# A change to a kernel

A Trainium2 kernel in Tile for eight cores. Each change is traced through the code before it is run; then its result is given, and at the end why.

## The inputs

From the reference program:

~~~python
D_MODEL = 1024
BATCH = 1
SEQ = 1024
DEPTH = 1
CHUNK = 64
Q_BLOCK = 128
PLE_DIM = 256
GDN_HEADS = 4
GDN_DK = 128
GDN_DV = 128
GDN_CONV = 4
MLA_HEADS = 4
MLA_NOPE = 128
MLA_ROPE = 64
MLA_V = 128
MLA_Q_LORA = 384
MLA_KV_LORA = 256
ROPE_THETA = 10000.0
D_FF = 2816
FFN_CONV = 3
ALPHA = (2.0 * DEPTH) ** 0.25
BETA = (8.0 * DEPTH) ** -0.25
NORM_EPS = 1e-6
GDN_QK = GDN_HEADS * GDN_DK
GDN_VW = GDN_HEADS * GDN_DV
D_IN = 2 * GDN_QK + 2 * GDN_VW + 2 * GDN_HEADS + MLA_Q_LORA + MLA_KV_LORA + MLA_ROPE
D_MIX = GDN_VW + MLA_HEADS * MLA_V
kernel_name = "hybrid_gdn_mla_convffn_deepnorm"
_drawn_inputs = setup_float32
def setup_float32(seed: int = 0) -> dict:
    key = jax.random.key(0)
    ks = jax.random.split(key, 24)
    f32 = jnp.float32
    L = DEPTH
    def nrm(k, shape, scale):
        return jax.random.normal(k, shape, f32) * scale
    dt = jnp.exp(jax.random.uniform(ks[5], (L, GDN_HEADS), f32, math.log(1e-3), math.log(1e-1)))
    return {
        "x": nrm(ks[0], (BATCH, SEQ, D_MODEL), 1.0),
        "p": nrm(ks[1], (L, BATCH, SEQ, PLE_DIM), 1.0),
        "w_in": nrm(ks[2], (L, D_MODEL, D_IN), D_MODEL ** -0.5),
        "gdn_conv_w": nrm(ks[3], (L, GDN_CONV, 2 * GDN_QK + GDN_VW), GDN_CONV ** -0.5),
        "gdn_a_log": jnp.log(jax.random.uniform(ks[4], (L, GDN_HEADS), f32, 1.0, 16.0)),
        "gdn_dt_bias": dt + jnp.log(-jnp.expm1(-dt)),
        "gdn_norm_g": 1.0 + nrm(ks[6], (L, GDN_DV), 0.02),
        "mla_q_norm_g": 1.0 + nrm(ks[7], (L, MLA_Q_LORA), 0.02),
        "mla_w_q_up": nrm(ks[8], (L, MLA_Q_LORA, MLA_HEADS * (MLA_NOPE + MLA_ROPE)), MLA_Q_LORA ** -0.5),
        "mla_kv_norm_g": 1.0 + nrm(ks[9], (L, MLA_KV_LORA), 0.02),
        "mla_w_kv_up": nrm(ks[10], (L, MLA_KV_LORA, MLA_HEADS * (MLA_NOPE + MLA_V)), MLA_KV_LORA ** -0.5),
        "w_out": nrm(ks[11], (L, D_MIX, D_MODEL), BETA * D_MIX ** -0.5),
        "ln1_g": 1.0 + nrm(ks[12], (L, D_MODEL), 0.02),
        "ln1_b": nrm(ks[13], (L, D_MODEL), 0.02),
        "ffn_w_up": nrm(ks[14], (L, D_MODEL, 2 * D_FF), D_MODEL ** -0.5),
        "ffn_conv_w": nrm(ks[15], (L, FFN_CONV, 2 * D_FF), FFN_CONV ** -0.5),
        "ffn_conv_b": nrm(ks[16], (L, 2 * D_FF), 0.01),
        "ffn_w_down": nrm(ks[17], (L, D_FF, D_MODEL), BETA * D_FF ** -0.5),
        "ple_w_gate": nrm(ks[18], (L, D_MODEL, D_MODEL), D_MODEL ** -0.5),
        "ple_b_gate": nrm(ks[19], (L, D_MODEL), 0.01),
        "ple_w_proj": nrm(ks[20], (L, PLE_DIM, D_MODEL), BETA * PLE_DIM ** -0.5),
        "ln2_g": 1.0 + nrm(ks[21], (L, D_MODEL), 0.02),
        "ln2_b": nrm(ks[22], (L, D_MODEL), 0.02),
    }
def setup_float32(seed=0):
    import zlib
    import numpy as np
    out = dict(_drawn_inputs(seed))
    spreads = {}
    factors = {'gdn_a_log': 2.87,
     'gdn_norm_g': 39.16,
     'mla_q_norm_g': 8.0,
     'mla_kv_norm_g': 8.0,
     'ln1_g': 2.844,
     'ln1_b': 2.722,
     'ffn_conv_b': 8.0,
     'ple_b_gate': 200.0,
     'ln2_g': 20.707,
     'ln2_b': 21.331}
    for name, (base, spread) in spreads.items():
        noise = np.random.default_rng([zlib.crc32(name.encode()), seed]).standard_normal(out[name].shape)
        drawn = base * np.exp(spread * noise) if base else spread * noise
        out[name] = __import__('jax').numpy.asarray(drawn.astype(out[name].dtype))
    for name, factor in factors.items():
        out[name] = (out[name] * factor).astype(out[name].dtype)
    return out
def setup_inputs():
    return {k: jnp.asarray(v).astype(jnp.bfloat16) for k, v in setup_float32(0).items()}
~~~

## The kernel

This version passes the check below. Parts that the changes do not touch are left out, as marked.

~~~python
import ml_dtypes
import numpy as np
import concourse.bass as bass
from concourse import mybir
F32 = mybir.dt.float32
BF = mybir.dt.bfloat16
ALU = mybir.AluOpType
ACT = mybir.ActivationFunctionType
AX = mybir.AxisListType
RG = [list(range(8))]
ALPHA = 2.0**0.25
EPS = 1e-6
# ... lines 13 to 15 left out
KB = 1024
# ... lines 17 to 20 left out
def _tables():
# ... lines 22 to 35 left out
    ropet = np.concatenate([cos, sin], 1).astype(np.float32)
    ct = np.concatenate([cos, cos], 1).T.reshape(64, 8, 128).transpose(1, 0, 2)
    st = np.concatenate([-sin, sin], 1).T.reshape(64, 8, 128).transpose(1, 0, 2)
# ... lines 39 to 53 left out
class _Region:
    def __init__(self, pool, base, end):
        self.pool, self.at, self.end = pool, base, end
    def tile(self, shape, dtype, name, bufs=1):
        n = 4 if dtype == F32 else 2
        for d in shape[1:]:
            n *= d
        n = (n + 31) // 32 * 32
        off = self.at
        self.at += n * bufs
        assert self.at <= self.end, (name, self.at, self.end)
        return self.pool.tile(shape, dtype, name=name, offset=off, bufs=bufs), off
def kernel(tc, ins, outs):
    nc = tc.nc
    V, S, G, T = nc.vector, nc.scalar, nc.gpsimd, nc.tensor
    ins = {k: v[tuple(slice(None) for _ in v.shape)] for k, v in ins.items()}
    I = {k: v[0] for k, v in ins.items()}
    pid = nc.sync.partition_id()
    constb_h, ropet_h, ropef_h, mk_h, ind_h, sel_h = [nc.inline_tensor(a, name=f"tbl{i}") for i, a in enumerate(_tables())]
    sync_dep = mybir.DependencyInfo(mybir.DependencyClass.Sync, mybir.DependencyReason.DATA)
# ... lines 74 to 76 left out
    def mm(out, l, r, start, stop, **kw):
        return T.matmul(out, l, r, start=start, stop=stop, **kw)
    def bc(ap, axis, n):
        a = ap.unsqueeze(axis)
        sh = list(a.shape)
        sh[axis] = n
        return a.to_broadcast(sh)
    nosync = mybir.DependencyInfo(mybir.DependencyClass.NoSync, mybir.DependencyReason.DATA)
# ... lines 85 to 94 stand in the diff
    with tc.sbuf_pool(name="sb", bufs=1) as pool, tc.psum_pool(name="psA", bufs=4) as psA, tc.psum_pool(
        name="psB", bufs=1
    ) as psB:
        def bankA():
            return psA.tile([128, 512], F32, name="bankA")
        def bankB():
            return psB.tile([128, 512], F32, name="bankB", bufs=4, offset=0)
        def tbankA():
            return psA.tile([128, 8, 128], BF, name="tbankA", tag="bankA")
        def tbankB():
            return psB.tile([128, 8, 128], BF, name="tbankB", tag="bankB", bufs=4, offset=0)
        oA, oB = 0, 13 * KB
        oC = oB + 32 * KB
        oD = oC + 16 * KB
        oE = oD + 44160
        top = 212800
        RA = _Region(pool, oA, oB)
        A = lambda shape, dt, name: RA.tile(shape, dt, name)[0]
        x_t = A([128, 1024], BF, "x_t")
        cb = A([128, 9, 128], BF, "cb")
        sel = A([128, 9], F32, "sel")
        colsE = A([128, 48], F32, "colsE")
        colsF = A([128, 22], F32, "colsF")
# ... lines 118 to 121 left out
        ones = A([128, 128], BF, "ones")
        eps_c = A([128, 1], F32, "eps_c")
        hl128 = A([128, 1], F32, "hl128")
        ident = cb[:, 0, :]
        Uinc = cb[:, 1, :]
        at = lambda shape, dt, name, off: pool.tile(shape, dt, name=name, offset=off)
        WUP = [128, 8, 2, 256]
        w_out = at([128, 8, 1024], BF, "w_out", oB)
        w_pg = at([128, 8, 1024], BF, "w_pg", oB + 16 * KB)
        wup, wdn = [None] * 11, [None] * 11
# ... lines 132 to 149 stand in the diff
            _Region(pool, eG1, eG2),
            _Region(pool, eG2, eM),
            _Region(pool, eM, eC),
            _Region(pool, eC, top),
        )
        G1 = lambda shape, dt, name, bufs=1: R1.tile(shape, dt, name, bufs)[0]
        G2 = lambda shape, dt, name, bufs=1: R2.tile(shape, dt, name, bufs)[0]
        M = lambda shape, dt, name, bufs=1: RM.tile(shape, dt, name, bufs)[0]
        C = lambda shape, dt, name, bufs=1: RC.tile(shape, dt, name, bufs)[0]
        Q4 = [128, 4, 128]
# ... lines 160 to 169 stand in the diff
            ld(tl[:, :, t0 : t0 + b - a], I["w_in"][:, a:b].rearrange("(k p) n -> p k n", p=128))
        rowsE = M([48, 128], BF, "rowsE")
        rowsF = M([22, 128], BF, "rowsF")
# ... lines 173 to 192 stand in the diff
        G.dma_start(out=rowsF[0:3, :], in_=ins["mla_q_norm_g"].rearrange("o (c f) -> (o c) f", f=128))
        G.dma_start(out=rowsF[3:5, :], in_=ins["mla_kv_norm_g"].rearrange("o (c f) -> (o c) f", f=128))
        G.dma_start(out=rowsF[5:6, :], in_=ins["gdn_norm_g"])
        G.dma_start(out=rowsF[6:14, :], in_=ins["ln1_g"].rearrange("o (c f) -> (o c) f", f=128))
        G.dma_start(out=rowsF[14:22, :], in_=ins["ln1_b"].rearrange("o (c f) -> (o c) f", f=128))
        w_qu = M([128, 3, 768], BF, "w_qu")
        w_kv = M([128, 2, 1024], BF, "w_kv")
        p_t = M([128, 256], BF, "p_t")
        w_pp, oPP = RM.tile([128, 2, 1024], BF, "w_pp")
        ropef = M([64, 2, 128], F32, "ropef")
        ld(w_qu[:], I["mla_w_q_up"].rearrange("(k p) n -> p k n", p=128))
        ld(w_kv[:], I["mla_w_kv_up"].rearrange("(k p) n -> p k n", p=128))
        nc.sync.dma_start(out=ropef[:], in_=ropef_h[bass.ds(pid * 64, 64), :].rearrange("p (a b) -> p a b", b=128))
# ... lines 206 to 222 stand in the diff
            warm = bankB()
            for _ in range(n):
                mm(warm[:, 0:128], ones[:], ones[:], True, True)
        warmup(24)
        tb = tbankA()
        for k in range(8):
            T.transpose(tb[:, k, :], x_t[:, k * 128 : (k + 1) * 128], ident)
# ... lines 230 to 248 left out
        f512 = lambda name: pool.tile([128, 512], F32, name=name, tag="f512", offset=oF, bufs=3)
        oF = eG1 + 25 * KB
        def proj(base, wt, bank, grp, st):
            if grp[0] == 0:
                st["ps"] = bank()
            elif grp[0] == 3:
                st["ps"] = bank()
            ps = st["ps"]
            for d in grp:
                n = d % 3
                for k in range(8):
                    mm(ps[:, n * 131 : (n + 1) * 131], wt[:, k, d * 128 : (d + 1) * 128], xT[:, k, :], k == 0, k == 7)
            if grp[-1] == 2:
                V.tensor_copy(pT[:, base : base + 3, :].rearrange("p a b -> p (a b)"), ps[:, 0:393])
            if grp[-1] == 3:
                S.copy(pT[:, base + 3, :], ps[:, 0:131])
        def conv(base, bank, grp, st):
            if grp[0] == 0:
                st["cv"] = bank()
            cv = st["cv"]
            for d in grp:
                for j in range(4):
                    mm(cv[:, d * 128 : (d + 1) * 128], diag[:, base + d, j, :], pT[:, base + d, j : j + 128], j == 0, j == 3)
        def silu_into(dst, src):
            e1, l1 = f512("e1"), f512("l1")
            S.activation(e1[:], src, ACT.Exp, scale=-1.0)
            S.activation(l1[:], e1[:], ACT.Ln, bias=1.0)
            S.activation(e1[:], l1[:], ACT.Exp, scale=-1.0)
# ... lines 277 to 307 stand in the diff
        gB = G1([128, 2, 4, 128], BF, "gB")
# ... lines 309 to 350 stand in the diff
            mm(ps_c[:, 4:8], ones[:], ghl[:, n, :], n == 0, n == 1)
        cc = G1([128, 8], F32, "cc")
# ... lines 353 to 417 stand in the diff
            pg3 = ps_g[p][:, 0:256].rearrange("p (a b) -> p a b", b=128)
            NN[p] = at([128, 2, 2, 128], BF, f"NN{p}", oNN + p * 1024)
            V.tensor_tensor(GT[:, hs_, :], pg3, Eq[:, hs_, :], ALU.mult)
            V.tensor_tensor(NN[p][:, 0], pg3, El8[:, hs_, :], ALU.mult)
            V.tensor_tensor(NN[p][:, 1], GT[:, hs_, :], bc(cb[:, 3, :], 1, 2), ALU.mult)
            for l in range(4):
                G.tensor_tensor(CT[l][:, hs_, :], GT[:, hs_, :], bc(cb[:, 5 + l, :], 1, 2), ALU.mult)
# ... lines 425 to 430 left out
        def apply(p, left, rt_):
            ps = bankA()
            mm(ps[:], ident, f4(left), True, False)
            for d in range(2):
                mm(rg(ps, 0, d), left[:, 1, d, :], rt_(d), False, False)
                mm(rg(ps, 1, d), rt_(d), left[:, 1, d, :], False, d == 1)
            nx = newXX(p)
            cp(p, f4(nx), ps[:])
            return nx
        rhsu = G2([128, 4, 256], BF, "rhsu")
        kdq = G2([128, 4, 256], BF, "kdq")
        vT = G2(Q4, BF, "vT")
        qT = G2(Q4, BF, "qT")
        base = G2([128, 4, 256], BF, "base")
# ... lines 445 to 447 left out
        def f_vconv():
            conv(8, bankB, (0, 1, 2, 3), sv)
            silu_into(flat(vT), sv["cv"][:])
        def f_tbk():
# ... lines 452 to 454 left out
            V.tensor_tensor(rhsu[:, :, 0:128], tbk[:, 0:4, :], bc(ex[:, 0:4], 2, 128), ALU.mult)
            V.tensor_tensor(kdq[:, :, 0:128], tbk[:, 0:4, :], bc(ex[:, 8:12], 2, 128), ALU.mult)
        def f_r0():
            ps_r0 = bankB()
            for h in range(4):
                o = ps_r0[:, h * 128 : (h + 1) * 128]
# ... lines 461 to 467 stand in the diff
                T.transpose(tbv[:, h, :], vT[:, h, :], ident)
            V.tensor_tensor(rhsu[:, :, 128:256], tbv[:, 0:4, :], bc(sb[:], 2, 128), ALU.mult)
        def f_qconv():
            conv(0, bankB, (0, 1, 2, 3), sq_)
            silu_into(flat(qT), sq_["cv"][:])
            V.tensor_tensor(base[:, :, 128:256], qT[:], egr[:], ALU.mult)
            G.tensor_tensor(qsq[:], qT[:], qT[:], ALU.mult)
        def f_qk():
# ... lines 476 to 479 left out
        def f_qn():
# ... lines 481 to 485 left out
        cqh, oCqh = RM.tile([128, 384], BF, "cqh")
        cqT = M([128, 3, 128], BF, "cqT")
        wqs = M([128, 3, 4, 64], BF, "wqs")
        wkT = at([128, 8, 128], BF, "wkT", oHalo)
        qn = A(Q4, BF, "qn")
        rr = [None, None]
# ... lines 492 to 501 stand in the diff
                G.tensor_copy(wqs[:, k, :, 32:64], wv[:, k, :, 128:160])
            tbq = tbankB()
            for k in range(3):
                T.transpose(tbq[:, k, :], cqh[:, k * 128 : (k + 1) * 128], ident)
            V.tensor_tensor(cqT[:], tbq[:, 0:3, :], bc(colsF[:, 0:3], 2, 128), ALU.mult)
        def f_wkT():
# ... lines 508 to 512 left out
        def f_qnope():
# ... lines 514 to 518 left out
        def f_qrope(i):
            ps = bankB()
            for h in range(4):
                for k in range(3):
                    l = w_qu[:, k, h * 192 + 128 : h * 192 + 192] if i == 0 else wqs[:, k, h, :]
                    mm(ps[0:64, h * 128 : (h + 1) * 128], l, cqT[:, k, :], k == 0, k == 2)
            rr[i] = f512(f"rr{i}")[0:64, :].rearrange("p (a b) -> p a b", b=128)
            V.tensor_tensor(rr[i], ps[0:64, :].rearrange("p (a b) -> p a b", b=128), bc(ropef[:, i, :], 1, 4), ALU.mult)
            if i == 1:
                G.tensor_tensor(qr[0:64], rr[0], rr[1], ALU.add)
        def f_qa(l):
            ps = bankB()
# ... lines 531 to 560 stand in the diff
                mm(rg(ps, 0, d), NN[p][:, 1, d, :], NN[p][:, 0, d, :], True, True)
# ... lines 562 to 568 stand in the diff
                mm(ps[:, d * 128 : (d + 1) * 128], W2[p][:, 1, d, :], W2[p][:, 0, d, :], True, True)
# ... lines 570 to 595 stand in the diff
                mm(ps[:, d * 256 : (d + 1) * 256], XX[p][:, 1, d, :], rhsu[:, 2 * p + d, :], True, True)
# ... lines 597 to 633 stand in the diff
        mx = M([128, 4, 4], F32, "mx")
        ol = at([128, 4, 2, 128], BF, "ol", oEgr)
        def scores(h):
            sc = psB.tile([128, 1024], F32, name=f"sc{h % 2}", offset=(h % 2) * 4096)
            for n in range(2):
                o = sc[:, n * 512 : (n + 1) * 512]
                for l in range(2):
                    mm(o, qa[:, l, h, :], KV[:, n * 4 : n * 4 + 4, 256 + l * 128 : 384 + l * 128], l == 0, False)
                mm(o, qr[:, h, :], KR[:, n * 512 : (n + 1) * 512], False, True)
            V.reduce_max(mx[:, h, 0:1], sc[:], AX.X)
            V.tensor_scalar(mx[:, h, 1:2], mx[:, h, 0:1], -SC, None, ALU.mult)
            P = PTP[:, 4096 + (h % 2) * 1024 : 5120 + (h % 2) * 1024]
            S.activation(P, sc[:], ACT.Exp, bias=mx[:, h, 1:2], scale=SC, accum_out=mx[:, h, 2:3])
            V.reciprocal(mx[:, h, 3:4], mx[:, h, 2:3])
            V.tensor_scalar(P, P, mx[:, h, 3:4], None, ALU.mult)
# ... lines 649 to 657 left out
        def olat(h):
            ps = bankA()
            for l in range(2):
                for r in range(8):
                    mm(ps[:, l * 128 : (l + 1) * 128], KV[:, r, l * 128 : (l + 1) * 128], PT[:, h, r, :], r == 0, r == 7)
            V.tensor_tensor(ol[:, h], ps[:, 0:256].rearrange("p (a b) -> p a b", b=128), bc(colsF[:, 3:5], 2, 128), ALU.mult)
        def wvup(h):
            ps = bankA()
# ... lines 666 to 695 stand in the diff
        for h in range(4):
            mm(ps_o[:, h * 128 : (h + 1) * 128], kdq[:, h, 128:256], uu[:, h, :], h == 0, False, skip_group_check=True)
        for h in range(4):
            mm(
                ps_o[:, h * 128 : (h + 1) * 128],
                CTt[:, h, :],
# ... lines 702 to 738 left out
        for n in range(2):
            ps = bankB()
            for k in range(2):
                mm(ps[:], ptT[:, k, :], w_pp[:, k, n * 512 : (n + 1) * 512], k == 0, k == 1)
            S.copy(pp[:, n * 512 : (n + 1) * 512], ps[:])
        tb = tbankB()
        for n in range(2):
# ... lines 746 to 755 stand in the diff
        y1, oY1 = RL.tile([128, 1024], F32, "y1")
        bs = L([128, 2, 6], F32, "bs")
        mv = L([128, 4], F32, "mv")
        for n in range(2):
            ps = bankA()
# ... lines 761 to 770 left out
        for n in range(2):
            sl = slice(n * 512, (n + 1) * 512)
            V.tensor_scalar(xh[:, sl], y1[:, sl], mv[:, 0:1], mv[:, 3:4], ALU.subtract, ALU.mult)
        hW = L([128, 8, 130], BF, "hW")
        tb = tbankA()
        for k in range(8):
            T.transpose(tb[:, k, :], xh[:, k * 128 : (k + 1) * 128], ident)
            if k % 2:
# ... lines 779 to 788 stand in the diff
        hs = L([128, 8, 2], BF, "hs")
        V.tensor_copy(hs[:], hW[:, :, 128:130])
        hr = L([128, 8, 16], BF, "hr")
        with tc.collective(replica_groups=RG, shared_outs=[hr[:]], sems=1) as c4:
            (r4,) = c4.sems
            c4.remote_dma_broadcast_einops(hr[:], hs[:].rearrange("p a b -> p (a b)"), remote_sem=r4, repeat="R p f -> S p R f")
            c4.wait_inc(r4, 16, acquire=[hr[:]])
# ... lines 796 to 818 left out
        RL.at = oSg + 768
# ... lines 820 to 860 left out
        with tc.collective(
            replica_groups=RG,
            shared_outs=[e[:] for e in (evs.append(at([128, 8, 512], BF, "every0", oD)) or evs.append(at([128, 8, 512], BF, "every1", oD + 8 * KB)) or evs)],
            sems=2,
        ) as c5:
            for n in range(2):
# ... lines 867 to 870 left out
                c5.remote_dma_broadcast_einops(evs[n][:], fin[:], remote_sem=c5.sems[n], repeat="R p f -> S p R f")
            for n in range(2):
                c5.wait_inc(c5.sems[n], 16, acquire=[evs[n][:]])
                nc.sync.dma_start(out=orow[:, :, n * 512 : (n + 1) * 512], in_=evs[n][:])
~~~

## The check

Each version is built for the chip and then run in the instruction-level simulator with its race detector on. The run must end, and the outputs must be finite and agree with the reference within bounds. A version can fail by a data race, a semaphore race, a deadlock, NaN or inf, wrong values, a read of memory that it has not written, or a refusal by the build. The simulator fills memory that was never written with NaN and refuses most reads of bytes that still belong to an earlier tile. Tile gives a tile its slot at its first write; tiles of one tag take their slots in the order in which the code first writes them, while other ready work may be reordered; a deadlock over slots is found when the kernel is built.

## Change 1, to the kernel above

~~~diff
--- before.py
+++ after.py
@@ -85,10 +85,14 @@
     def after(inst, prev):
         tc.add_manual_dep(inst.ins, prev.ins.name, nosync, reason="activation table order")
         return inst
+    def last_send():
+        return next(i.name for i in reversed(nc.cur_bb.bb.instructions) if type(i).__name__.startswith("InstRemoteDMABroadcast"))
     flat = lambda t: t[:].rearrange("p a b -> p (a b)")
     bulk = []
-    def ld(dst, src):
+    def ld(dst, src, behind=None):
         i = nc.sync.dma_start(out=dst, in_=src)
+        if behind is not None:
+            tc.add_manual_dep(i.ins, behind, sync_dep, reason="leave the queue to the exchange")
         if len(bulk) >= 3:
             tc.add_manual_dep(i.ins, bulk[-3], sync_dep, reason="keep the queue short ahead of the exchanges")
         bulk.append(i.ins.name)
@@ -132,18 +136,18 @@
         for j in range(2):
             wup[j] = at(WUP, BF, f"wup{j}", oC + j * 8 * KB)
         w_k = at([128, 8, 512], BF, "w_k", oD)
-        w_ab = at([128, 8, 712], BF, "w_ab", oD + 8192)
+        w_ab = at([128, 8, 704], BF, "w_ab", oD + 8192)
         w_v = at([128, 8, 512], BF, "w_v", oD + 19584)
         w_q = at([128, 8, 512], BF, "w_q", oD + 27776)
         w_z = at([128, 8, 512], BF, "w_z", oD + 35968)
-        def load_wup(j, off=None):
+        def load_wup(j, off=None, behind=None):
             if off is not None:
                 wup[j] = at(WUP, BF, f"wup{j}", off)
             for g in range(2):
                 c0 = g * 2816 + j * 256
-                ld(wup[j][:, :, g, :], I["ffn_w_up"][:, c0 : c0 + 256].rearrange("(k p) n -> p k n", p=128))
+                ld(wup[j][:, :, g, :], I["ffn_w_up"][:, c0 : c0 + 256].rearrange("(k p) n -> p k n", p=128), behind)
         def load_wdn(j):
-            wdn[j] = at([128, 2, 1024], BF, f"wdn{j}", oE + j * 4 * KB)
+            wdn[j] = at([128, 2, 1024], BF, f"wdn{j}", oE + (j + (j > 4)) * 4 * KB)
             ld(wdn[j][:], I["ffn_w_down"][j * 256 : (j + 1) * 256, :].rearrange("(k p) n -> p k n", p=128))
         eG1, eG2, eM, eC = oE, oE + 31 * KB, oE + 54 * KB, oE + 86 * KB
         R1, R2, RM, RC = (
@@ -160,10 +164,10 @@
         V.memset(ones[:], 1.0)
         V.memset(eps_c[:], EPS)
         V.memset(hl128[:], float(-0.5 * np.log(128.0)))
-        S.preload_act_table_set("silu_and_others")
+        i_set6a = S.preload_act_table_set("natural_log_exp_and_others")
         diag_, oDiag = RC.tile([128, 6144], BF, "diag")
         diag = diag_[:].rearrange("p (i j c) -> p i j c", j=4, c=128)
-        pT, oPT = RC.tile([128, 12, 131], BF, "pT")
+        pT = C([128, 12, 131], BF, "pT")
         xT = C([128, 8, 131], BF, "xT")
         halo, oHalo = RM.tile([3, 1024], BF, "halo")
         def load_win(tl, a, b, t0=0):
@@ -173,20 +177,22 @@
         rowsL = M([88, 2, 128], BF, "rowsL")
         ropet = M([128, 64], F32, "ropet")
         ad = M([128, 2, 4], BF, "ad")
+        w_b8 = M([128, 8, 8], BF, "w_b8")
         qr = M([66, 4, 128], BF, "qr")
         KR = M([66, 1024], BF, "KR")
         nc.sync.dma_start(out=x_t[:], in_=I["x"][bass.ds(pid * 128, 128), :])
         nc.sync.dma_start(out=cb[:, 0, :], in_=constb_h[:, 0:128])
+        nc.sync.dma_start(out=w_b8[:], in_=I["w_in"][:, 2048:2056].rearrange("(k p) n -> p k n", p=128))
         nc.sync.dma_start(out=rowsE[:], in_=I["gdn_conv_w"].rearrange("t (c f) -> (t c) f", f=128))
         nc.sync.dma_start(out=halo[:], in_=I["x"][bass.ds((pid * 128 + 1021) % 1024, 3), :])
         nc.sync.dma_start(out=sel[:], in_=sel_h[bass.ds(pid * 128, 128), :])
         load_win(w_k, 512, 1024)
-        load_win(w_ab, 2048, 2760)
         nc.sync.dma_start(out=cb[:, 1:9, :], in_=constb_h[:, 128:1152].rearrange("p (a b) -> p a b", b=128))
+        load_win(w_v, 1024, 1536)
+        load_win(w_ab, 2056, 2760)
         nc.sync.dma_start(out=ropet[:], in_=ropet_h[bass.ds(pid * 128, 128), :])
         nc.sync.dma_start(out=KR[64:66, :], in_=mk_h[bass.ds(pid * 2, 2), :])
         nc.sync.dma_start(out=qr[64:66, :, :], in_=ind_h[:, :, :])
-        load_win(w_v, 1024, 1536)
         load_win(w_q, 0, 512)
         G.dma_start(out=ad[:, 0, :], in_=ins["gdn_a_log"].to_broadcast([128, 4]))
         G.dma_start(out=ad[:, 1, :], in_=ins["gdn_dt_bias"].to_broadcast([128, 4]))
@@ -206,17 +212,16 @@
         load_win(w_z, 1536, 2048)
         nc.sync.dma_start(out=p_t[:], in_=I["p"][0])
         ld(w_pp[:], I["ple_w_proj"].rearrange("(k p) n -> p k n", p=128))
-        for h in range(2):
-            ld(w_out[:, 4 - 4 * h : 8 - 4 * h, :], I["w_out"][512 - 512 * h : 1024 - 512 * h, :].rearrange("(k p) n -> p k n", p=128))
+        def load_w_out(h, behind=None):
+            ld(w_out[:, 4 * h : 4 * h + 4, :], I["w_out"][512 * h : 512 * h + 512, :].rearrange("(k p) n -> p k n", p=128), behind)
+        def load_w_pg(h, behind=None):
+            ld(w_pg[:, 4 * h : 4 * h + 4, :], I["ple_w_gate"][512 * h : 512 * h + 512, :].rearrange("(k p) n -> p k n", p=128), behind)
+        load_w_out(0)
         cwr = I["ffn_conv_w"].rearrange("t (c f) -> (t c) f", f=128)
         nc.sync.dma_start(out=rowsL[:, 0, :], in_=cwr[0:88, :])
         nc.sync.dma_start(out=rowsL[0:44, 1, :], in_=cwr[88:132, :])
         nc.sync.dma_start(out=rowsL[44:88, 1, :], in_=ins["ffn_conv_b"].rearrange("o (c f) -> (o c) f", f=128))
         nc.sync.dma_start(out=bgate[:], in_=ins["ple_b_gate"])
-        for h in range(2):
-            ld(w_pg[:, 4 * h : 4 * h + 4, :], I["ple_w_gate"][512 * h : 512 * h + 512, :].rearrange("(k p) n -> p k n", p=128))
-        for j in range(2):
-            load_wup(j)
         manual = tc.manual_schedule(engines={mybir.EngineType.PE})
         manual.__enter__()
         def warmup(n):
@@ -277,31 +282,24 @@
             V.tensor_tensor(dst, src, e1[:], ALU.mult)
         kT = G1(Q4, BF, "kT")
         sk, sv, sq_ = {}, {}, {}
-        proj(4, w_k, bankA, (0, 1, 2), sk)
-        proj(4, w_k, bankA, (3,), sk)
-        conv(4, bankA, (0, 1, 2, 3), sk)
-        i_silu = S.activation(flat(kT), sk["cv"][:], ACT.Silu)
-        i_set6 = after(S.preload_act_table_set("natural_log_exp_and_others"), i_silu)
-        ps_abq = bankB()
+        ps_ab = bankB()
         for k in range(8):
-            mm(ps_abq[:, 0:392], xT[:, k, 3:131], w_ab[:, k, 0:392], k == 0, k == 7)
-        abq = M([128, 392], F32, "abq")
-        V.tensor_copy(abq[:, 0:8], ps_abq[:, 0:8])
+            mm(ps_ab[:, 0:8], xT[:, k, 3:131], w_b8[:, k, :], k == 0, k == 7)
         ab = G1([128, 8], F32, "ab")
-        V.tensor_tensor(ab[:, 0:4], abq[:, 0:4], ad[:, 1, :], ALU.add)
-        V.tensor_scalar(ab[:, 4:8], abq[:, 4:8], -1.0, None, ALU.mult)
+        V.tensor_tensor(ab[:, 0:4], ps_ab[:, 0:4], ad[:, 1, :], ALU.add)
+        V.tensor_scalar(ab[:, 4:8], ps_ab[:, 4:8], -1.0, None, ALU.mult)
         nab = G1([128, 8], F32, "nab")
         V.scalar_tensor_tensor(nab[:], ab[:], -1.0, ab[:], ALU.mult, ALU.min)
-        after(S.activation(nab[:], nab[:], ACT.Exp), i_set6)
+        after(S.activation(nab[:], nab[:], ACT.Exp), i_set6a)
         S.activation(nab[:], nab[:], ACT.Ln, bias=1.0)
         sp = G1([128, 8], F32, "sp")
         V.scalar_tensor_tensor(sp[:], ab[:], 0.0, nab[:], ALU.max, ALU.add)
         ea = G1([128, 4], F32, "ea")
-        after(S.activation(ea[:], ad[:, 0, :], ACT.Exp), i_set6)
+        i_ea = after(S.activation(ea[:], ad[:, 0, :], ACT.Exp), i_set6a)
         g = G1([128, 4], F32, "g")
         V.scalar_tensor_tensor(g[:], sp[:, 0:4], -1.0, ea[:], ALU.mult, ALU.mult)
         sb = G1([128, 4], F32, "sb")
-        S.activation(sb[:], sp[:, 4:8], ACT.Exp, scale=-0.5)
+        i_sb = S.activation(sb[:], sp[:, 4:8], ACT.Exp, scale=-0.5)
         ghl = G1([128, 2, 4], BF, "ghl")
         V.tensor_copy(ghl[:, 0, :], g[:])
         V.tensor_tensor(ghl[:, 1, :], g[:], ghl[:, 0, :], ALU.subtract)
@@ -309,42 +307,9 @@
         V.tensor_copy(gB[:].rearrange("p a b c -> p (a b) c"), bc(ghl[:].rearrange("p a b -> p (a b)"), 2, 128))
         sbB = G1(Q4, BF, "sbB")
         V.tensor_copy(sbB[:], bc(sb[:], 2, 128))
-        ps_kv = bankB()
-        for k in range(8):
-            mm(ps_kv[:, 0:320], xT[:, k, 3:131], w_ab[:, k, 392:712], k == 0, k == 7)
-        kvs = M([128, 640], BF, "kvs")
-        G.memset(kvs[:, 512:640], 0.0)
-        st = M([128, 8], F32, "st")
-        kvf = M([128, 320], F32, "kvf")
-        V.tensor_copy(kvf[:, 256:320], ps_kv[:, 256:320])
-        junk = M([128, 384], BF, "junk")
-        after(S.activation(junk[:, 0:256], ps_kv[:, 0:256], ACT.Square, accum_out=st[:, 0:1]), i_set6)
-        S.activation(st[:, 1:2], st[:, 0:1], ACT.Ln, scale=1.0 / 256, bias=eps_c[:])
-        S.activation(st[:, 2:3], st[:, 1:2], ACT.Exp, scale=-0.5)
-        V.tensor_scalar(kvs[:, 0:256], ps_kv[:, 0:256], st[:, 2:3], None, ALU.mult)
-        rt = M([128, 4, 32], F32, "rt")
-        kr = M([128, 64], BF, "kr")
-        cos_, sin_ = ropet[:, 0:32], ropet[:, 32:64]
-        G.tensor_tensor(rt[:, 0, :], kvf[:, 256:288], cos_, ALU.mult)
-        G.tensor_tensor(rt[:, 1, :], kvf[:, 288:320], sin_, ALU.mult)
-        G.tensor_tensor(rt[:, 2, :], kvf[:, 256:288], sin_, ALU.mult)
-        G.tensor_tensor(rt[:, 3, :], kvf[:, 288:320], cos_, ALU.mult)
-        G.tensor_tensor(kr[:, 0:32], rt[:, 0, :], rt[:, 1, :], ALU.subtract)
-        G.tensor_tensor(kr[:, 32:64], rt[:, 2, :], rt[:, 3, :], ALU.add)
-        S.copy(abq[:, 8:392], ps_abq[:, 8:392])
-        rF = tbankB()
-        T.transpose(rF[:, 0, 0:22], rowsF[:], cb[0:22, 0, 0:22])
-        V.tensor_copy(colsF[:], rF[:, 0, 0:22])
-        sq = G1(Q4, BF, "sq")
-        V.tensor_tensor(sq[:], kT[:], kT[:], ALU.mult)
-        ps_ss = bankA()
-        mm(ps_ss[:], ones[:], flat(sq), True, True)
-        lnr = f512("lnr")
-        S.activation(lnr[:], ps_ss[:], ACT.Ln, bias=eps_c[:])
-        rk = f512("rk")
-        S.activation(rk[:], lnr[:], ACT.Exp, scale=-0.5)
-        proj(8, w_v, bankB, (0, 1, 2), sv)
-        ps_c = bankA()
+        proj(4, w_k, bankA, (0, 1, 2), sk)
+        proj(4, w_k, bankA, (3,), sk)
+        ps_c = bankB()
         for n in range(2):
             mm(ps_c[:, 0:4], Uinc, ghl[:, n, :], n == 0, n == 1)
         for n in range(2):
@@ -353,65 +318,116 @@
         V.tensor_copy(cc[:], ps_c[:, 0:8])
         ngc = G1([128, 4], F32, "ngc")
         V.tensor_scalar(ngc[:], cc[:, 0:4], -1.0, None, ALU.mult)
-        ps_sb = bankA()
+        ps_sb = bankB()
         for h in range(4):
             mm(ps_sb[:, h * 128 : (h + 1) * 128], sbB[:, h, :], ident, True, True)
+        conv(4, bankA, (0, 1, 2, 3), sk)
+        i_set18 = after(after(S.preload_act_table_set("silu_and_others"), i_sb), i_ea)
+        i_silu = after(S.activation(flat(kT), sk["cv"][:], ACT.Silu), i_set18)
+        i_set6 = after(S.preload_act_table_set("natural_log_exp_and_others"), i_silu)
         ps_rq = bankA()
         for h in range(4):
             o = ps_rq[:, h * 128 : (h + 1) * 128]
             mm(o, gB[:, 0, h, :], Uinc, True, False)
             mm(o, gB[:, 1, h, :], Uinc, False, False)
             mm(o, ident, cb[:, 2, :], False, True)
+        sq = G1(Q4, BF, "sq")
+        V.tensor_tensor(sq[:], kT[:], kT[:], ALU.mult)
+        proj(8, w_v, bankB, (0,), sv)
+        ps_ss = bankA()
+        mm(ps_ss[:], ones[:], flat(sq), True, True)
+        lnr = f512("lnr")
+        after(S.activation(lnr[:], ps_ss[:], ACT.Ln, bias=eps_c[:]), i_set6)
+        rk = f512("rk")
+        S.activation(rk[:], lnr[:], ACT.Exp, scale=-0.5)
         ksb = f512("ksb")
         V.tensor_tensor(ksb[:], ps_sb[:], flat(kT), ALU.mult)
         kp = G2(Q4, BF, "kp")
         V.tensor_tensor(flat(kp), ksb[:], rk[:], ALU.mult)
         Eq = G2(Q4, BF, "Eq")
         for h in range(4):
-            S.activation(Eq[:, h, :], ps_rq[:, h * 128 : (h + 1) * 128], ACT.Exp, bias=ngc[:, h : h + 1])
+            after(S.activation(Eq[:, h, :], ps_rq[:, h * 128 : (h + 1) * 128], ACT.Exp, bias=ngc[:, h : h + 1]), i_set6)
         ex = G2([128, 12], F32, "ex")
         kdl = G1([128, 4], F32, "kdl")
         V.tensor_tensor(kdl[:], cc[:, 4:8], cc[:, 0:4], ALU.subtract)
-        S.activation(ex[:, 0:8], cc[:], ACT.Exp)
-        S.activation(ex[:, 8:12], kdl[:], ACT.Exp)
-        tbl = tbankB()
-        for l in range(2):
-            T.transpose(tbl[:, l, :], kvs[:, l * 128 : (l + 1) * 128], ident)
-        T.transpose(tbl[0:64, 2, :], kr[:], ident)
-        V.tensor_copy(kvs[:, 256:512], tbl[:, 0:2, :].rearrange("p a b -> p (a b)"))
-        V.tensor_copy(kvs[0:64, 512:640], tbl[0:64, 2, :])
-        KV = at([128, 8, 640], BF, "KV", oD + 8192)
-        with tc.collective(replica_groups=RG, shared_outs=[KV[:]], sems=1) as c1:
-            (r1,) = c1.sems
-            c1.remote_dma_broadcast_einops(KV[:], kvs[:], remote_sem=r1, repeat="R p f -> S p R f")
-            c1.wait_inc(r1, 16, acquire=[KV[:]])
-        P2 = [128, 2, 128]
-        proj(8, w_v, bankB, (3,), sv)
-        ps_g = [bankA(), bankA()]
-        for h in range(4):
-            mm(ps_g[h // 2][:, (h % 2) * 128 : (h % 2 + 1) * 128], kp[:, h, :], kp[:, h, :], True, True)
+        after(S.activation(ex[:, 0:8], cc[:], ACT.Exp), i_set6)
+        after(S.activation(ex[:, 8:12], kdl[:], ACT.Exp), i_set6)
+        proj(8, w_v, bankB, (1, 2), sv)
         tbe = tbankA()
         for h in range(4):
             T.transpose(tbe[:, h, :], Eq[:, h, :], ident)
         El8 = G1(Q4, BF, "El8")
         V.tensor_tensor(El8[:], tbe[:, 0:4, :], bc(cb[:, 4, :], 1, 4), ALU.mult)
+        proj(8, w_v, bankB, (3,), sv)
+        kvs = M([128, 640], BF, "kvs")
+        G.memset(kvs[:, 512:640], 0.0)
+        st = M([128, 8], F32, "st")
+        kvf = M([128, 320], F32, "kvf")
+        junk = M([128, 384], BF, "junk")
+        rt = M([128, 4, 32], F32, "rt")
+        kr = M([128, 64], BF, "kr")
+        abq = M([128, 384], F32, "abq")
+        KV = at([128, 8, 640], BF, "KV", oD + 8192)
+        def f_kv():
+            ps_kv = bankB()
+            for k in range(8):
+                mm(ps_kv[:, 0:320], xT[:, k, 3:131], w_ab[:, k, 384:704], k == 0, k == 7)
+            V.tensor_copy(kvf[:, 256:320], ps_kv[:, 256:320])
+            S.activation(junk[:, 0:256], ps_kv[:, 0:256], ACT.Square, accum_out=st[:, 0:1])
+            S.activation(st[:, 1:2], st[:, 0:1], ACT.Ln, scale=1.0 / 256, bias=eps_c[:])
+            S.activation(st[:, 2:3], st[:, 1:2], ACT.Exp, scale=-0.5)
+            V.tensor_scalar(kvs[:, 0:256], ps_kv[:, 0:256], st[:, 2:3], None, ALU.mult)
+            cos_, sin_ = ropet[:, 0:32], ropet[:, 32:64]
+            G.tensor_tensor(rt[:, 0, :], kvf[:, 256:288], cos_, ALU.mult)
+            G.tensor_tensor(rt[:, 1, :], kvf[:, 288:320], sin_, ALU.mult)
+            G.tensor_tensor(rt[:, 2, :], kvf[:, 256:288], sin_, ALU.mult)
+            G.tensor_tensor(rt[:, 3, :], kvf[:, 288:320], cos_, ALU.mult)
+            G.tensor_tensor(kr[:, 0:32], rt[:, 0, :], rt[:, 1, :], ALU.subtract)
+            G.tensor_tensor(kr[:, 32:64], rt[:, 2, :], rt[:, 3, :], ALU.add)
+        def f_cq():
+            ps_cq = bankB()
+            for k in range(8):
+                mm(ps_cq[:, 0:384], xT[:, k, 3:131], w_ab[:, k, 0:384], k == 0, k == 7)
+            S.copy(abq[:], ps_cq[:, 0:384])
+            rF = tbankB()
+            T.transpose(rF[:, 0, 0:22], rowsF[:], cb[0:22, 0, 0:22])
+            V.tensor_copy(colsF[:], rF[:, 0, 0:22])
+        def f_tbl():
+            tbl = tbankB()
+            for l in range(2):
+                T.transpose(tbl[:, l, :], kvs[:, l * 128 : (l + 1) * 128], ident)
+            T.transpose(tbl[0:64, 2, :], kr[:], ident)
+            V.tensor_copy(kvs[:, 256:512], tbl[:, 0:2, :].rearrange("p a b -> p (a b)"))
+            V.tensor_copy(kvs[0:64, 512:640], tbl[0:64, 2, :])
+            with tc.collective(replica_groups=RG, shared_outs=[KV[:]], sems=1) as c1:
+                (r1,) = c1.sems
+                c1.remote_dma_broadcast_einops(KV[:], kvs[:], remote_sem=r1, repeat="R p f -> S p R f")
+                c1.wait_inc(r1, 16, acquire=[KV[:]])
+        P2 = [128, 2, 128]
+        ps_g = [bankA(), bankA()]
+        for h in range(4):
+            mm(ps_g[h // 2][:, (h % 2) * 128 : (h % 2 + 1) * 128], kp[:, h, :], kp[:, h, :], True, True)
         GT = G1(Q4, BF, "GT")
         CT = [G1(Q4, BF, f"CT{l}") for l in range(4)]
         oXX = R1.at
-        R1.at += 2 * 3 * 1024
+        R1.at += 2 * 2 * 1024
         oY = R1.at
-        R1.at += 2 * 2 * 512
+        R1.at += 2 * 4 * 512
         oNN = R1.at
         R1.at += 2 * 2 * 1024 + 2 * 512
         assert R1.at <= oF, (R1.at - eG1)
         NN, W2, W4, XX = [None] * 2, [None] * 2, [None] * 2, [None] * 2
         def newXX(p):
-            return pool.tile([128, 2, 2, 128], BF, name=f"XX{p}", tag=f"XX{p}", offset=oXX + p * 3072, bufs=3)
+            return pool.tile([128, 2, 2, 128], BF, name=f"XX{p}", tag=f"XX{p}", offset=oXX + p * 2048, bufs=2)
         def cp(p, dst, src):
             if p == 0:
                 V.tensor_copy(dst, src)
             else:
                 S.copy(dst, src)
+        Y = [[at(P2, BF, f"Y{p}{l}", oY + (p * 4 + l) * 512) for l in range(4)] for p in range(2)]
+        for p in range(2):
+            for l in range(4):
+                G.memset(Y[p][l][:], 0.0)
         f4 = lambda t: t[:].rearrange("p k h f -> p (k h f)")
         for p in range(2):
             hs_ = slice(2 * p, 2 * p + 2)
@@ -461,7 +477,7 @@
                 mm(o, gB[:, 0, h, :], Uinc, True, False)
                 mm(o, gB[:, 1, h, :], Uinc, False, True)
             S.activation(flat(egr), ps_r0[:], ACT.Exp)
-            G.tensor_tensor(base[:, :, 0:128], bc(ident, 1, 4), bc(ex[:, 4:8], 2, 128), ALU.mult)
+        G.tensor_tensor(base[:, :, 0:128], bc(ident, 1, 4), bc(ex[:, 4:8], 2, 128), ALU.mult)
         def f_tbv():
             tbv = tbankB()
             for h in range(4):
@@ -492,10 +508,10 @@
         qa, oQA = RM.tile([128, 2, 4, 128], BF, "qa")
         mq = {}
         def f_cqT():
-            S.activation(junk[:, 0:384], abq[:, 8:392], ACT.Square, accum_out=st[:, 3:4])
+            S.activation(junk[:, 0:384], abq[:], ACT.Square, accum_out=st[:, 3:4])
             S.activation(st[:, 4:5], st[:, 3:4], ACT.Ln, scale=1.0 / 384, bias=eps_c[:])
             S.activation(st[:, 5:6], st[:, 4:5], ACT.Exp, scale=-0.5)
-            G.tensor_scalar(cqh[:], abq[:, 8:392], st[:, 5:6], None, ALU.mult)
+            G.tensor_scalar(cqh[:], abq[:], st[:, 5:6], None, ALU.mult)
             wv = w_qu[:].rearrange("p k (h f) -> p k h f", f=192)
             for k in range(3):
                 G.tensor_copy(wqs[:, k, :, 0:32], wv[:, k, :, 160:192])
@@ -531,30 +547,48 @@
             for h in range(4):
                 mm(ps[:, h * 128 : (h + 1) * 128], wkT[:, h * 2 + l, :], qn[:, h, :], True, True)
             V.tensor_scalar(qa[:, l].rearrange("p a b -> p (a b)"), ps[:], colsF[:, 3 + l : 4 + l], None, ALU.mult)
+        ps_zt = {}
+        def f_z(a, b):
+            if a == 0:
+                ps_zt["z"] = bankB()
+            for k in range(a, b):
+                mm(ps_zt["z"][:], xT[:, k, 3:131], w_z[:, k, :], k == 0, k == 7)
+            if b == 8:
+                silu_into(flat(gz), ps_zt["z"][:])
         fills = [
-            f_vconv,
-            f_tbk,
-            lambda: proj(0, w_q, bankB, (0,), sq_),
-            lambda: proj(0, w_q, bankB, (1,), sq_),
-            lambda: proj(0, w_q, bankB, (2,), sq_),
-            lambda: proj(0, w_q, bankB, (3,), sq_),
-            f_tbv,
-            f_r0,
-            f_qconv,
-            f_cqT,
-            f_wkT,
-            f_qk,
-            f_qnope,
-            f_qn,
-            lambda: f_qrope(0),
-            lambda: f_qrope(1),
-            lambda: f_qa(0),
-            lambda: f_qa(1),
+            (2048, f_vconv),
+            (2560, f_kv),
+            (512, f_tbk),
+            (3100, f_cq),
+            (512, f_tbv),
+            (384, f_tbl),
+            (1024, f_r0),
+            (1048, lambda: proj(0, w_q, bankB, (0,), sq_)),
+            (1048, lambda: proj(0, w_q, bankB, (1,), sq_)),
+            (1048, lambda: proj(0, w_q, bankB, (2,), sq_)),
+            (1048, lambda: proj(0, w_q, bankB, (3,), sq_)),
+            (384, f_cqT),
+            (2048, f_qconv),
+            (1024, f_wkT),
+            (1536, f_qnope),
+            (512, f_qk),
+            (1536, lambda: f_qrope(0)),
+            (1536, lambda: f_qrope(1)),
+            (16, f_qn),
+            (512, lambda: f_qa(0)),
+            (512, lambda: f_qa(1)),
+            (2048, lambda: f_z(0, 4)),
+            (2048, lambda: f_z(4, 8)),
         ]
-        def fill(n=1):
-            for _ in range(n):
-                if fills:
-                    fills.pop(0)()
+        owed = [0]
+        def fillt(cols):
+            owed[0] += cols
+            while fills and owed[0] >= fills[0][0] // 2:
+                c, fn = fills.pop(0)
+                owed[0] -= c
+                fn()
+            if not fills:
+                owed[0] = 0
         for p in range(2):
             ps = bankA()
             for d in range(2):
@@ -562,7 +596,7 @@
                 mm(rg(ps, 1, d), NN[p][:, 0, d, :], NN[p][:, 1, d, :], True, True)
             W2[p] = at([128, 2, 2, 128], BF, f"W2{p}", oNN + 2048 + p * 1024)
             cp(p, f4(W2[p]), ps[:])
-            fill()
+            fillt(700)
         for p in range(2):
             ps = bankA()
             for d in range(2):
@@ -570,26 +604,50 @@
             W4[p] = at(P2, BF, f"W4{p}", oNN + 4096 + p * 512)
             cp(p, flat(W4[p]), ps[:, 0:256])
             XX[p] = apply(p, XX[p], lambda d: W2[p][:, 0, d, :])
-        fill()
+        fillt(700)
         for p in range(2):
             XX[p] = apply(p, XX[p], lambda d: W4[p][:, d, :])
-        fill()
+        fillt(700)
+        def blocks(ap, n, odd):
+            v = ap.rearrange("p h (m e n) -> p h m e n", e=2, n=n)
+            return v[:, :, :, odd, :]
+        def blk1(ap, n, odd):
+            return ap.rearrange("p (m e n) -> p m e n", e=2, n=n)[:, :, odd, :]
         for l in range(4):
-            Y = [None, None]
+            n = 8 << l
+            pair = lambda t: t.rearrange("p (h m n) -> p h m n", h=2, n=n)
             for p in range(2):
                 ps = bankA()
                 for d in range(2):
-                    mm(ps[:, d * 128 : (d + 1) * 128], CT[l][:, 2 * p + d, :], XX[p][:, 0, d, :], True, True)
-                Y[p] = pool.tile(P2, BF, name=f"Y{p}", tag=f"Y{p}", offset=oY + p * 1024, bufs=2)
-                cp(p, flat(Y[p]), ps[:, 0:256])
-            fill()
+                    mm(ps[:, d * 64 : (d + 1) * 64], CT[l][:, 2 * p + d, :], blk1(XX[p][:, 0, d, :], n, 0), True, True)
+                cp(p, blocks(Y[p][l][:], n, 0), pair(ps[:, 0:128]))
+            fillt(500)
             for p in range(2):
-                XX[p] = apply(p, XX[p], lambda d: Y[p][:, d, :])
-            fill(2)
-        while len(fills) > 4:
-            fill()
+                ps = bankA()
+                for kind in ((0, 1) if l < 3 else (1,)):
+                    X = XX[p][:, kind]
+                    o = ps[:, kind * 128 : kind * 128 + 128]
+                    if p:
+                        mm(o, ident, blocks(X, n, kind), True, False)
+                    for d in range(2):
+                        if kind == 0:
+                            a, b = XX[p][:, 1, d, :], blk1(Y[p][l][:, d, :], n, 0)
+                        else:
+                            a, b = Y[p][l][:, d, :], blk1(XX[p][:, 1, d, :], n, 1)
+                        mm(o[:, d * 64 : (d + 1) * 64], a, b, p == 0, p == 0 or d == 1)
+                for kind in ((0, 1) if l < 3 else (1,)):
+                    X = blocks(XX[p][:, kind], n, kind)
+                    o = pair(ps[:, kind * 128 : kind * 128 + 128])
+                    if p == 0:
+                        V.tensor_tensor(X, o, X, ALU.add)
+                    else:
+                        S.copy(X, o)
+            fillt(900)
+        while any(fn is f_tbv for _, fn in fills):
+            fills.pop(0)[1]()
         wn = G2(Q4, BF, "wn")
         uu = G2(Q4, BF, "uu")
+        gz = G2(Q4, BF, "gz")
         for p in range(2):
             ps = bankA()
             for d in range(2):
@@ -597,37 +655,39 @@
             pv = ps[:].rearrange("p (a b) -> p a b", b=256)
             V.tensor_scalar(wn[:, p * 2 : p * 2 + 2, :], pv[:, :, 0:128], -1.0, None, ALU.mult)
             S.copy(uu[:, p * 2 : p * 2 + 2, :], pv[:, :, 128:256])
-        for j in range(6):
-            load_wdn(j)
-        fill(2)
-        snd = at([128, 8, 192], BF, "snd", oPT)
+        fillt(900)
+        snd = at([128, 8, 192], BF, "snd", oD)
         CTt = G2(Q4, BF, "CTt")
-        for hp in range(2):
-            ps = bankA()
-            for d in range(2):
-                h = hp * 2 + d
-                o = ps[:, d * 256 : (d + 1) * 256]
-                mm(o, ident, base[:, h, :], True, False)
-                mm(o, wn[:, h, :], kdq[:, h, :], False, True)
-            pv = ps[:].rearrange("p (a b) -> p a b", b=256)
-            for vh in range(2):
-                dst = snd[:, hp * 4 : hp * 4 + 4, :].rearrange("p (h v) f -> p h v f", v=2)[:, :, vh, 0:128]
-                if vh == 0:
-                    V.tensor_copy(dst, pv[:, :, 0:128])
-                else:
-                    S.copy(dst, pv[:, :, 0:128])
-            if hp == 0:
-                psb = bankA()
-                for h in range(4):
-                    mm(psb[:, h * 128 : (h + 1) * 128], kdq[:, h, 0:128], uu[:, h, :], True, True)
-                V.tensor_copy(snd[:, :, 128:192], psb[:].rearrange("p (a b) -> p a b", b=64))
-            S.copy(CTt[:, hp * 2 : hp * 2 + 2, :], pv[:, :, 128:256])
+        psa = bankA()
+        for h in range(4):
+            o = psa[:, h * 128 : (h + 1) * 128]
+            mm(o, ident, base[:, h, 0:128], True, False)
+            mm(o, wn[:, h, :], kdq[:, h, 0:128], False, True)
+        psb = bankA()
+        for h in range(4):
+            mm(psb[:, h * 128 : (h + 1) * 128], kdq[:, h, 0:128], uu[:, h, :], True, True)
+        sv_ = snd[:].rearrange("p (h v) f -> p h v f", v=2)
+        pa3 = psa[:].rearrange("p (a b) -> p a b", b=128)
+        V.tensor_copy(sv_[:, :, 0, 0:128], pa3)
+        S.copy(sv_[:, :, 1, 0:128], pa3)
+        V.tensor_copy(snd[:, :, 128:192], psb[:].rearrange("p (a b) -> p a b", b=64))
         AB = G2([128, 8, 192], BF, "AB")
         with tc.collective(replica_groups=RG, shared_outs=[AB[:]], sems=1) as c2:
             (r2,) = c2.sems
             c2.remote_dma_broadcast_einops(AB[:], snd[:], remote_sem=r2, rearrange="R p S f -> S p R f")
+            t2 = last_send()
             c2.wait_inc(r2, 16, acquire=[AB[:]])
-        fill(99)
+        load_w_out(1, t2)
+        load_w_pg(0, t2)
+        while fills:
+            c, fn = fills.pop(0)
+            fn()
+        psc = bankA()
+        for h in range(4):
+            o = psc[:, h * 128 : (h + 1) * 128]
+            mm(o, ident, base[:, h, 128:256], True, False)
+            mm(o, wn[:, h, :], kdq[:, h, 128:256], False, True)
+        S.copy(flat(CTt), psc[:])
         V.tensor_copy(KR[0:64, :].rearrange("p (r f) -> p r f", f=128), KV[0:64, :, 512:640])
         PTP = at([128, 6144], BF, "PTP", oDiag)
         PT = PTP[:, 0:4096].rearrange("p (b a c) -> p b a c", a=8, c=128)
@@ -666,30 +726,35 @@
             for l in range(2):
                 mm(ps[:, 0:128], w_kv[:, l, h * 256 + 128 : h * 256 + 256], ol[:, h, l, :], l == 0, l == 1)
             S.copy(catT[:, 4 + h, :], ps[:, 0:128])
-        scores(0)
-        scores(1)
         Sall = G2([128, 8, 64], BF, "Sall")
         G.memset(Sall[:, 0, :], 0.0)
         V.tensor_copy(Sall[:, 1, :], AB[:, 0, 128:192])
-        ps_z = bankA()
+        scores(0)
         for n in range(1, 7):
             ps = bankA()
             mm(ps[:, 0:64], AB[:, n, 0:128], Sall[:, n, :], True, True)
             V.tensor_tensor(Sall[:, n + 1, :], ps[:, 0:64], AB[:, n, 128:192], ALU.add)
-            for k in ((n - 1,) if n < 5 else (2 * n - 6, 2 * n - 5)):
-                mm(ps_z[:], xT[:, k, 3:131], w_z[:, k, :], k == 0, k == 7)
+            if n == 3:
+                scores(1)
         Sin = G2([128, 8, 64], BF, "Sin")
         with tc.collective(replica_groups=RG, shared_outs=[Sin[:]], sems=1) as c3:
             (r3,) = c3.sems
             c3.remote_dma_broadcast_einops(Sin[:], Sall[:], remote_sem=r3, rearrange="R p S f -> S p R f")
+            t3 = last_send()
             c3.wait_inc(r3, 16, acquire=[Sin[:]])
-        gz = G2(Q4, BF, "gz")
-        silu_into(flat(gz), ps_z[:])
+        load_w_pg(1, t3)
+        for j in range(2):
+            load_wup(j, None, t3)
+        lnbc = at([128, 2, 1024], BF, "lnbc", oE + 20 * KB)
+        for n, nm in ((0, "g"), (1, "b")):
+            nc.sync.dma_start(out=lnbc[:, n, :], in_=ins["ln1_" + nm].to_broadcast([128, 1024]))
+        for j in range(5):
+            load_wdn(j)
         for j, o in ((2, oD), (3, oD + 19584), (4, oD + 27776), (5, oD + 35968)):
             load_wup(j, o)
         trans(0)
+        scores(2)
         trans(1)
-        scores(2)
         scores(3)
         olat(0)
         ps_o = bankA()
@@ -746,10 +811,10 @@
             T.transpose(tb[:, n, 0:88], rowsL[:, n, :], cb[0:88, 0, 0:88])
         V.tensor_copy(colsL[:].rearrange("p (a b) -> p a b", b=88), tb[:, 0:2, 0:88])
         manual.__exit__(None, None, None)
-        RL = _Region(pool, oE + 44 * KB, eC)
+        RL = _Region(pool, oE + 48 * KB, eC)
         L = lambda shape, dt, name, bufs=1: RL.tile(shape, dt, name, bufs)[0]
         load_wup(6, oD + 8192)
-        for j in range(6, 11):
+        for j in range(5, 11):
             load_wdn(j)
         load_wup(7, eC)
         load_wup(8, eC + 8 * KB)
@@ -779,10 +844,8 @@
                 V.tensor_scalar(hW[:, k, 2:130], tb[:, k, :], colsF[:, 6 + k : 7 + k], colsF[:, 14 + k : 15 + k], ALU.mult, ALU.add)
             else:
                 S.activation(hW[:, k, 2:130], tb[:, k, :], ACT.Identity, scale=colsF[:, 6 + k : 7 + k], bias=colsF[:, 14 + k : 15 + k])
-        lnbc = L([128, 2, 1024], BF, "lnbc")
         lnbc2 = L([128, 2, 1024], BF, "lnbc2")
         for n, nm in ((0, "g"), (1, "b")):
-            nc.sync.dma_start(out=lnbc[:, n, :], in_=ins["ln1_" + nm].to_broadcast([128, 1024]))
             nc.sync.dma_start(out=lnbc2[:, n, :], in_=ins["ln2_" + nm].to_broadcast([128, 1024]))
         load_wup(9, oB)
         load_wup(10, oB + 8 * KB)
~~~

### Trace

1. Hunks in order.
- `last_send` and `behind` add sync dependencies on loads.
- `w_ab` shrinks to 704 columns; `wdn` skips 4 KiB after j=4.
- The first table set changes; `pT` drops its offset; `w_b8` is new; loads are reordered.
- `w_out`, `w_pg`, `wup` loads are split and moved.
- Gates come before `proj(4)`, with banks reassigned; the kv, cq and c1 code becomes fills.
- `XX` gets 2 buffers, `Y` eight fixed tiles.
- `base[:, :, 0:128]` is written outside `f_r0`.
- Fills are cost-driven; the four inverse levels work on half columns in place.
- `snd` moves to oD; the products for `snd` and `CTt` split into psa, psb and psc; z moves into fills.
- `scores` and `trans` are reordered; `lnbc` is fixed at oE+20 KiB; RL starts at 48 KiB.

2. Columns of `w_in`. `w_b8` takes 2048:2056, so `ps_ab[:, 0:8]` holds the old columns 0:8. `w_ab` starts at 2056: cq is 0:384 (old 8:392) and kv is 384:704 (old 392:712). Each V instruction on `ps_ab` has one PSUM input, and `ad` is in SBUF. `w_b8` is loaded under that name before use. The shift is consistent.

3. R1 bytes. Printed before `oXX`: kT 1024, gB 2048, sbB 1024, sq 1024, El8 1024, GT 1024, CT 4096, ten small tiles at 32: 11584. XX 4096 + Y 4096 + NN 5120 gives 24896, against 25600. The former XX 6144 + Y 2048 is the same 8192, so growth is zero. R2 still holds one `gz`. In RM, `w_b8` adds 128 and `abq` gives back 32: +96. Printed RM tiles: up to KR 6560; w_qu to ropef 14336 makes 20896; abq 1536, kvs 1280, st 32, kvf 1280, junk 768, rt 512, kr 128 make 26432; cqh 768, cqT 768, wqs 1536, qa 2048, mx 64 make 31616 of 32768. Other RM tiles could stand in left-out lines, so 1152 bytes is an upper bound on the margin. The printed lines show no overflow.

4. Activation tables. Could an Exp run under the Silu set? The first Exps on `nab` and `ea` are tied to `i_set6a`; Ln on `nab` feeds `sp`, which feeds `i_sb`. `i_set18` is after both `i_sb` and `i_ea`; Silu is after `i_set18`, `i_set6` after Silu. `lnr`, `Eq` and `ex` are tied to `i_set6`, and `rk` needs `lnr`. The Exps in fills lack the tie, but their matmuls follow `ps_ss` in the manual PE order, and `ps_ss` needs `sq`, hence `kT`, hence Silu. `i_set6` is then ready and stands earlier in the code. No printed path breaks this.

5. Does `f_z` meet `gz` before the name exists? Run `fillt`. Owed 700: half of 2048 is 1024, no pop. 1400: `f_vconv`, owed −648. Then 52, 752. Level 0: 1252, then 2152 ≥ 1280: `f_kv`, −408. Level 1: 92, then 992: `f_tbk`, 480. Level 2: 980, then 1880 ≥ 1550: `f_cq`, −1220. Level 3: −720, 180; `f_tbv` needs 256, so none. The `while any(fn is f_tbv ...)` loop then pops `f_tbv`. After `uu`, 900 makes 1080: `f_tbl` (696) and `f_r0` (−328). `f_z` runs only in `while fills`, after `gz = G2(...)`.

6. Producers under that order. `rhsu` is complete after `f_tbk` and `f_tbv`, before `wn`. `psa` needs `base[:, h, 0:128]`, now written outside `f_r0`, and `kdq[:, h, 0:128]` from `f_tbk`. `psc` reads the 128:256 halves after every fill; `f_qconv` writes that half of `base`. The writer of `kdq[:, h, 128:256]` is in left-out lines. `colsF` and `abq` come from `f_cq`, before `f_cqT`. `f_kv` precedes `f_tbl`.

7. Overlays. `KV` covers oD+8192 to oD+18432, inside old `w_ab`, whose readers `f_kv` and `f_cq` precede `f_tbl`; remote writes go through `shared_outs=[KV[:]]`. `snd`, 3072 bytes at oD, covers `w_k`, last read in `proj(4)`; `pT` is still needed by `f_qconv`, and is no longer overlaid by `snd`. `wup[2]` at oD comes after c2's send in code. `w_z` is last read in `f_z`, before `load_wup(5)`.

8. The half-column levels, first trip n=8. `Eq[j,i]` has bias `-gc[j]` and column sums over i, so GT and CT are transposed lower matrices; `mm(CT, X0)` gives C·X0. C has odd block rows and even block columns and X is block diagonal, so C·X0 is nonzero only in even columns. Each d yields 64 columns, and `blocks(Y, 8, 0)` receives [128,2,8,8]; odd blocks hold the memset zero. X0 changes by X0·Y, even columns: `kind == 0` multiplies X1ᵀ by Y's even columns. X1 changes by Yᵀ·X1, odd columns: `kind == 1` does that. At n=16, m is 4. At n=64, m is 1 and only kind 1 runs; its sole later reader is `XX[p][:, 1, d, :]`.

9. In-place safety. Both kinds' matmuls are issued before either write into X, and Tile orders write after read. For p=0 the add takes one PSUM and one SBUF input.

10. PSUM bits for p=1. The ident matmul starts columns 0:128 and both d matmuls add. Kind 1 then starts in the same bank. The Trainium skill's PSUM page says a starting matmul clears the written bits of the whole bank but not its data. Kind 0 has no later accumulation, so its sums stay. Its stop flag falls only on d=1, over columns 64:128; the page says that flag has no effect on hardware. `apply` stops only on its last block too. A check on groups could see more, but none is printed.

11. Slots. `XX` needs two: the source is finished before the third tile's first write, which follows the second apply's matmuls. In bank A, `tbe` and `ps_g` need banks whose readers (ACT copy, Silu, Eq) precede them. In bank B each tile that is read, `ps_sb` apart, is evacuated without needing a later one. `scores(2)` writes P half 0 after `trans(0)`; `scores(3)` writes half 1 after `trans(1)`.

12. Tail memory. `wdn` 0–4 use oE to +20 KiB, `lnbc` 20–24, `wdn` 5–10 use 24–48; RL starts at 48 and lost a 4 KiB `lnbc`, so its end is unchanged. R1's readers below `oF` end with the fills, before these loads.

13. Queue. Could `behind` make a cycle? `t2` and `t3` name sends already traced, and `bulk[-3]` points backwards. No send reads the data loaded behind it. `last_send` depends on an instruction type's name, which no printed line confirms.

14. Weighing. No certain fault follows. The riskiest access is the in-place half update of XX with Y's odd blocks, closed by `G.memset(Y[p][l][:], 0.0)` and the even/odd structure of step 8. Residual risks are the group check, RM's margin and `last_send`. The forecast is a pass.

Verdict before the run: it passes the check (chance of passing: 77 in 100).

### Result

The version passed the check.

## Why change 1 passed

A near version read memory that it had not written, or went out of bounds:

~~~text
concourse.bass_interp.WorkerFailure: Worker process crashed during simulation: 1 (exit code 1), 2 (exit code 1), 3 (exit code 1), 4 (exit code 1), 5 (exit code 1), 6 (exit code 1), 7 (exit code 1), 8 (exit code 1)
Worker 1 raised RuntimeError: Attempt to read data for sbuf tensor rhsu_521 (id: 91) accessed memory that's partially uninitialized
(The other workers' errors are in this exception's `raised`, and on stderr.)
~~~

From that version to this one:

~~~diff
--- before.py
+++ after.py
@@ -478,5 +478,5 @@
                 mm(o, gB[:, 1, h, :], Uinc, False, True)
             S.activation(flat(egr), ps_r0[:], ACT.Exp)
-            G.tensor_tensor(base[:, :, 0:128], bc(ident, 1, 4), bc(ex[:, 4:8], 2, 128), ALU.mult)
+        G.tensor_tensor(base[:, :, 0:128], bc(ident, 1, 4), bc(ex[:, 4:8], 2, 128), ALU.mult)
         def f_tbv():
             tbv = tbankB()
@@ -559,8 +559,8 @@
             (2048, f_vconv),
             (2560, f_kv),
+            (512, f_tbk),
             (3100, f_cq),
-            (512, f_tbk),
+            (512, f_tbv),
             (384, f_tbl),
-            (512, f_tbv),
             (1024, f_r0),
             (1048, lambda: proj(0, w_q, bankB, (0,), sq_)),
@@ -644,4 +644,6 @@
                         S.copy(X, o)
             fillt(900)
+        while any(fn is f_tbv for _, fn in fills):
+            fills.pop(0)[1]()
         wn = G2(Q4, BF, "wn")
         uu = G2(Q4, BF, "uu")
~~~

The easiest place to break was the inverse's result being applied to `rhsu`. Two fills write its halves: `f_tbk` writes `rhsu[:, :, 0:128]` and `f_tbv` writes `rhsu[:, :, 128:256]`. `mm(..., XX[p][:, 1, d, :], rhsu[:, 2 * p + d, :], ...)` reads both, and `fillt` pops by cost only.

In the near version the list ran `f_vconv`, `f_kv`, `f_cq`, `f_tbk`, `f_tbl`, `f_tbv`. The last `fillt(900)` brings `owed` to 692, pops `f_tbk` and leaves 180, below the 192 that `f_tbl` needs. `f_tbv` behind it has not run when the matmul is issued. That fits "rhsu_521 ... partially uninitialized"; the message names only the tensor, and this matmul is the only reader of `rhsu` in the printed lines.

In the passing version `owed` is also 180 there, below the 256 for `f_tbv`. The line `while any(fn is f_tbv for _, fn in fills):` is what forces it.

A second hole sat behind the first. In the near version the next `fillt(900)` would have left `f_r0` queued (184 against 512), so `psa` would have read `base[:, h, 0:128]` unwritten (not run). Moving that `G.tensor_tensor` out of `f_r0` closes it at any count; at the passing version's count the same `fillt(900)` also pops `f_r0` before `psa` (696 against 512).

The deciding rule, no read before a write, comes from the message and the stated check.

On a chip. No chip run of this version is shown, and a pass in the simulator leaves that open.

The trace in hindsight. The forecast was right. Steps 5 and 6 decided it: the recount gives the same 180 before the forced loop, with `f_tbv` popped ahead of `wn` and `base[:, h, 0:128]` written outside `f_r0`. Step 14 ranked the `Y` update as riskiest, while the near run shows the `rhsu` fill. 

The pass settles, for the build and simulator, the doubts over the group check, RM's 1152-byte upper margin and the type name in `last_send`. Step 6 left the writer of `kdq[:, h, 128:256]` to lines not printed; step 4 leaned on the scheduler taking the earlier, ready `i_set6` first.

To carry over. When fixed filler calls become a cost-driven queue, run its counter by hand up to each consumer. Check that every fill that consumer needs has been popped or is forced there, including small writes tucked inside a later fill.
